# Stepping of paired background generators, and the order and PSUM placement of the state-update matmuls in the GLA/retention chunk loop

A Trainium2 kernel in Tile, reviewed for correctness before it was run.

## The reference

~~~python
import math
import jax, jax.numpy as jnp
from jax import lax
import numpy as np
D_MODEL = 1024
BATCH = 1
SEQ = 512
DEPTH = 2
DEC_BATCH = 8
DEC_SEQ = 4
PAST_LEN = 4096
PAGE_SIZE = 128
N_META = 16
MIX_WIDTH = D_MODEL // 2
GLA_HEADS = 4
GLA_DV = MIX_WIDTH // GLA_HEADS
GLA_DK = GLA_DV // 2
GLA_GATE_RANK = 16
GLA_GATE_NORM = 16.0
GLA_CHUNK = 16
SSM_HEAD_DIM = 64
SSM_HEADS = MIX_WIDTH // SSM_HEAD_DIM
SSM_GROUPS = 2
SSM_STATE = 64
SSM_CONV = 4
SSM_CONV_DIM = MIX_WIDTH + 2 * SSM_GROUPS * SSM_STATE
SSM_CHUNK = 128
RET_HEADS = 4
RET_DV = MIX_WIDTH // RET_HEADS
RET_DK = RET_DV // 2
RET_CHUNK = 128
ROPE_BASE = 10000.0
D_FF = 4 * D_MODEL
ALPHA = (2 * DEPTH) ** 0.25
BETA = (8 * DEPTH) ** -0.25
N_BRANCH = 3
SPLIT_SIZES = (GLA_HEADS * GLA_DK, GLA_HEADS * GLA_DK, MIX_WIDTH, MIX_WIDTH, GLA_GATE_RANK,
               MIX_WIDTH, SSM_CONV_DIM, SSM_HEADS,
               RET_HEADS * RET_DK, RET_HEADS * RET_DK, MIX_WIDTH, MIX_WIDTH,
               N_BRANCH * D_MODEL)
D_IN_PROJ = sum(SPLIT_SIZES)
kernel_name = 'hybrid_gla_ssd_retention_decoder_step'
def layer_norm(x, w, b, eps=1e-5):
    xf = x.astype(jnp.float32)
    mu = jnp.mean(xf, axis=-1, keepdims=True)
    var = jnp.mean(jnp.square(xf - mu), axis=-1, keepdims=True)
    return ((xf - mu) * lax.rsqrt(var + eps) * w + b).astype(x.dtype)
def rms_norm(x, w=None, eps=1e-6):
    xf = x.astype(jnp.float32)
    y = xf * lax.rsqrt(jnp.mean(xf * xf, axis=-1, keepdims=True) + eps)
    if w is not None:
        y = y * w
    return y.astype(x.dtype)
def rotary(x, pos):
    half = x.shape[-1] // 2
    inv_freq = ROPE_BASE ** (-jnp.arange(half, dtype=jnp.float32) / half)
    ang = pos.astype(jnp.float32)[:, None] * inv_freq[None, :]
    cos = jnp.cos(ang)[None, :, None, :]
    sin = jnp.sin(ang)[None, :, None, :]
    xf = x.astype(jnp.float32)
    x1, x2 = xf[..., :half], xf[..., half:]
    return jnp.concatenate([x1 * cos - x2 * sin, x1 * sin + x2 * cos], axis=-1).astype(x.dtype)
def gated_linear_recurrence(q, k, v, g, s0, chunk):
    f32 = jnp.float32
    b, t, h, _ = q.shape
    dv = v.shape[-1]
    n = t // chunk
    scalar_decay = g.shape[-1] == 1
    mask = jnp.tril(jnp.ones((chunk, chunk), dtype=bool))[None, :, :, None, None]
    def blocks(a):
        return a.astype(f32).reshape(b, n, chunk, h, a.shape[-1]).swapaxes(0, 1)
    def step(s, inp):
        qc, kc, vc, gc = inp
        G = jnp.cumsum(gc, axis=1)
        G_end = G[:, -1]
        diff = G[:, :, None] - G[:, None, :]
        decay = jnp.exp(jnp.where(mask, diff, -jnp.inf))
        if scalar_decay:
            att = jnp.einsum('bthk,bshk->btsh', qc, kc) * decay[..., 0]
        else:
            att = jnp.einsum('bthk,bshk,btshk->btsh', qc, kc, decay)
        o = (jnp.einsum('btsh,bshv->bthv', att, vc)
             + jnp.einsum('bthk,bhkv->bthv', qc * jnp.exp(G), s))
        s_new = (jnp.exp(G_end)[..., None] * s
                 + jnp.einsum('bshk,bshv->bhkv', kc * jnp.exp(G_end[:, None] - G), vc))
        return s_new, o
    s_fin, o = lax.scan(step, s0.astype(f32), (blocks(q), blocks(k), blocks(v), blocks(g)))
    o = o.swapaxes(0, 1).reshape(b, t, h, dv)
    return o.astype(v.dtype), s_fin.astype(s0.dtype)
def run_recurrence(q, k, v, g, s0, chunk, prompt):
    if not prompt:
        return gated_linear_recurrence(q, k, v, g, s0, q.shape[1])
    o_meta, s = gated_linear_recurrence(q[:, :N_META], k[:, :N_META], v[:, :N_META],
                                        g[:, :N_META], s0, N_META)
    o_body, s = gated_linear_recurrence(q[:, N_META:], k[:, N_META:], v[:, N_META:],
                                        g[:, N_META:], s, chunk)
    return jnp.concatenate([o_meta, o_body], axis=1), s
def token_mixers(u, pos, state, wl, prompt):
    b, t, _ = u.shape
    f32 = jnp.float32
    dtype = u.dtype
    proj = jnp.einsum('btd,de->bte', u, wl['w_in'])
    offs = np.cumsum(SPLIT_SIZES)[:-1].tolist()
    (gla_q, gla_k, gla_v, gla_r, gla_a, ssm_z, ssm_xbc, ssm_dt,
     ret_q, ret_k, ret_v, ret_g, gate_logits) = jnp.split(proj, offs, axis=-1)
    if prompt:
        s_gla = jnp.zeros((b, GLA_HEADS, GLA_DK, GLA_DV), dtype)
        s_ssm = jnp.zeros((b, SSM_HEADS, SSM_STATE, SSM_HEAD_DIM), dtype)
        conv_buf = jnp.zeros((b, SSM_CONV - 1, SSM_CONV_DIM), dtype)
        s_ret = jnp.zeros((b, RET_HEADS, RET_DK, RET_DV), dtype)
    else:
        s_gla, s_ssm, conv_buf, s_ret = state
    q = gla_q.reshape(b, t, GLA_HEADS, GLA_DK) * (GLA_DK ** -0.5)
    k = gla_k.reshape(b, t, GLA_HEADS, GLA_DK)
    v = gla_v.reshape(b, t, GLA_HEADS, GLA_DV)
    a = jnp.einsum('btr,re->bte', gla_a, wl['w_gla_a2']) + wl['b_gla_a']
    g = (jax.nn.log_sigmoid(a.astype(f32)) / GLA_GATE_NORM).reshape(b, t, GLA_HEADS, GLA_DK)
    o, s_gla_new = run_recurrence(q, k, v, g, s_gla, GLA_CHUNK, prompt)
    y_gla = jax.nn.silu(gla_r) * rms_norm(o, wl['w_gla_norm']).reshape(b, t, MIX_WIDTH)
    xbc_in = jnp.concatenate([conv_buf.astype(dtype), ssm_xbc], axis=1)
    conv_new = xbc_in[:, -(SSM_CONV - 1):]
    cw = wl['conv_w']
    xbc = sum(cw[i] * xbc_in[:, i:i + t] for i in range(SSM_CONV)) + wl['conv_b']
    xbc = jax.nn.silu(xbc)
    xs, bm, cm = jnp.split(xbc, [MIX_WIDTH, MIX_WIDTH + SSM_GROUPS * SSM_STATE], axis=-1)
    dt = jax.nn.softplus(ssm_dt.astype(f32) + wl['dt_bias'])
    a_neg = -jnp.exp(wl['a_log'].astype(f32))
    xh = xs.reshape(b, t, SSM_HEADS, SSM_HEAD_DIM)
    rep = SSM_HEADS // SSM_GROUPS
    bh = jnp.repeat(bm.reshape(b, t, SSM_GROUPS, SSM_STATE), rep, axis=2)
    ch = jnp.repeat(cm.reshape(b, t, SSM_GROUPS, SSM_STATE), rep, axis=2)
    v_ssm = (xh.astype(f32) * dt[..., None]).astype(dtype)
    o, s_ssm_new = run_recurrence(ch, bh, v_ssm, (dt * a_neg)[..., None], s_ssm, SSM_CHUNK, prompt)
    y = o + wl['d_skip'][:, None] * xh
    y = (y.reshape(b, t, MIX_WIDTH) * jax.nn.silu(ssm_z)).reshape(b, t, SSM_GROUPS, MIX_WIDTH // SSM_GROUPS)
    y_ssm = rms_norm(y).reshape(b, t, MIX_WIDTH) * wl['w_ssm_norm']
    q = rotary(ret_q.reshape(b, t, RET_HEADS, RET_DK), pos)
    k = rotary(ret_k.reshape(b, t, RET_HEADS, RET_DK), pos) * (RET_DK ** -0.5)
    v = ret_v.reshape(b, t, RET_HEADS, RET_DV)
    log_gamma = jnp.log1p(-jnp.exp2(-5.0 - jnp.arange(RET_HEADS, dtype=f32)))
    g = jnp.broadcast_to(log_gamma[:, None], (b, t, RET_HEADS, 1))
    o, s_ret_new = run_recurrence(q, k, v, g, s_ret, RET_CHUNK, prompt)
    y_ret = jax.nn.silu(ret_g) * rms_norm(o).reshape(b, t, MIX_WIDTH)
    gates = jax.nn.sigmoid(gate_logits.reshape(b, t, N_BRANCH, D_MODEL))
    merged = (gates[..., 0, :] * jnp.einsum('btm,md->btd', y_gla, wl['w_gla_out'])
              + gates[..., 1, :] * jnp.einsum('btm,md->btd', y_ssm, wl['w_ssm_out'])
              + gates[..., 2, :] * jnp.einsum('btm,md->btd', y_ret, wl['w_ret_out']))
    out = jnp.einsum('btd,de->bte', merged, wl['w_o'])
    return out, (s_gla_new, s_ssm_new, conv_new, s_ret_new)
def run_trunk(x, pos, states, ln_in_w, ln_in_b, layer_w, prompt):
    x = layer_norm(x, ln_in_w, ln_in_b)
    collected = ([], [], [], [])
    for l in range(DEPTH):
        wl = {name: arr[l] for name, arr in layer_w.items()}
        st = None if prompt else tuple(s[l] for s in states)
        mix, new_st = token_mixers(x, pos, st, wl, prompt)
        h = layer_norm(ALPHA * x + mix, wl['ln1_w'], wl['ln1_b'])
        hid = jnp.square(jax.nn.relu(jnp.einsum('btd,df->btf', h, wl['w_ff1']) + wl['b_ff1']))
        ff = jnp.einsum('btf,fd->btd', hid, wl['w_ff2']) + wl['b_ff2']
        x = layer_norm(ALPHA * h + ff, wl['ln2_w'], wl['ln2_b'])
        for store, s in zip(collected, new_st):
            store.append(s)
    return x, tuple(jnp.stack(store) for store in collected)
def setup_inputs(seed: int = 0) -> dict:
    key = jax.random.key(seed)
    ks = jax.random.split(key, 32)
    nrm = jax.random.normal
    f32 = jnp.float32
    dt0 = jnp.exp(jax.random.uniform(ks[15], (DEPTH, SSM_HEADS), minval=math.log(1e-3), maxval=math.log(1e-1)))
    return {
        'x_prompt': nrm(ks[0], (BATCH, SEQ, D_MODEL), f32),
        'x_sample': nrm(ks[1], (DEC_BATCH, DEC_SEQ, D_MODEL), f32),
        'state_gla': nrm(ks[2], (DEPTH, DEC_BATCH, GLA_HEADS, GLA_DK, GLA_DV), f32),
        'state_ssm': 0.1 * nrm(ks[3], (DEPTH, DEC_BATCH, SSM_HEADS, SSM_STATE, SSM_HEAD_DIM), f32),
        'state_conv': nrm(ks[4], (DEPTH, DEC_BATCH, SSM_CONV - 1, SSM_CONV_DIM), f32),
        'state_ret': nrm(ks[5], (DEPTH, DEC_BATCH, RET_HEADS, RET_DK, RET_DV), f32),
        'meta_tokens': nrm(ks[6], (N_META, D_MODEL), f32),
        'ln_in_w': 1.0 + 0.02 * nrm(ks[7], (D_MODEL,), f32),
        'ln_in_b': 0.02 * nrm(ks[8], (D_MODEL,), f32),
        'w_in': nrm(ks[9], (DEPTH, D_MODEL, D_IN_PROJ), f32) * D_MODEL ** -0.5,
        'w_gla_a2': nrm(ks[10], (DEPTH, GLA_GATE_RANK, GLA_HEADS * GLA_DK), f32) * GLA_GATE_RANK ** -0.5,
        'b_gla_a': 0.02 * nrm(ks[11], (DEPTH, GLA_HEADS * GLA_DK), f32),
        'w_gla_norm': 1.0 + 0.02 * nrm(ks[12], (DEPTH, GLA_DV), f32),
        'conv_w': nrm(ks[13], (DEPTH, SSM_CONV, SSM_CONV_DIM), f32) * SSM_CONV ** -0.5,
        'conv_b': 0.02 * nrm(ks[14], (DEPTH, SSM_CONV_DIM), f32),
        'dt_bias': dt0 + jnp.log(-jnp.expm1(-dt0)),
        'a_log': jnp.log(jax.random.uniform(ks[16], (DEPTH, SSM_HEADS), minval=1.0, maxval=16.0)),
        'd_skip': 1.0 + 0.02 * nrm(ks[17], (DEPTH, SSM_HEADS), f32),
        'w_ssm_norm': 1.0 + 0.02 * nrm(ks[18], (DEPTH, MIX_WIDTH), f32),
        'w_gla_out': nrm(ks[19], (DEPTH, MIX_WIDTH, D_MODEL), f32) * (BETA * MIX_WIDTH ** -0.5),
        'w_ssm_out': nrm(ks[20], (DEPTH, MIX_WIDTH, D_MODEL), f32) * (BETA * MIX_WIDTH ** -0.5),
        'w_ret_out': nrm(ks[21], (DEPTH, MIX_WIDTH, D_MODEL), f32) * (BETA * MIX_WIDTH ** -0.5),
        'w_o': nrm(ks[22], (DEPTH, D_MODEL, D_MODEL), f32) * (BETA * D_MODEL ** -0.5),
        'ln1_w': 1.0 + 0.02 * nrm(ks[23], (DEPTH, D_MODEL), f32),
        'ln1_b': 0.02 * nrm(ks[24], (DEPTH, D_MODEL), f32),
        'w_ff1': nrm(ks[25], (DEPTH, D_MODEL, D_FF), f32) * (BETA * D_MODEL ** -0.5),
        'b_ff1': 0.02 * nrm(ks[26], (DEPTH, D_FF), f32),
        'w_ff2': nrm(ks[27], (DEPTH, D_FF, D_MODEL), f32) * (BETA * D_FF ** -0.5),
        'b_ff2': 0.02 * nrm(ks[28], (DEPTH, D_MODEL), f32),
        'ln2_w': 1.0 + 0.02 * nrm(ks[29], (DEPTH, D_MODEL), f32),
        'ln2_b': 0.02 * nrm(ks[30], (DEPTH, D_MODEL), f32),
    }
def reference(x_prompt, x_sample, state_gla, state_ssm, state_conv, state_ret, meta_tokens,
              ln_in_w, ln_in_b, w_in, w_gla_a2, b_gla_a, w_gla_norm, conv_w, conv_b, dt_bias,
              a_log, d_skip, w_ssm_norm, w_gla_out, w_ssm_out, w_ret_out, w_o, ln1_w, ln1_b,
              w_ff1, b_ff1, w_ff2, b_ff2, ln2_w, ln2_b):
    layer_w = {
        'w_in': w_in, 'w_gla_a2': w_gla_a2, 'b_gla_a': b_gla_a, 'w_gla_norm': w_gla_norm,
        'conv_w': conv_w, 'conv_b': conv_b, 'dt_bias': dt_bias, 'a_log': a_log, 'd_skip': d_skip,
        'w_ssm_norm': w_ssm_norm, 'w_gla_out': w_gla_out, 'w_ssm_out': w_ssm_out,
        'w_ret_out': w_ret_out, 'w_o': w_o, 'ln1_w': ln1_w, 'ln1_b': ln1_b,
        'w_ff1': w_ff1, 'b_ff1': b_ff1, 'w_ff2': w_ff2, 'b_ff2': b_ff2,
        'ln2_w': ln2_w, 'ln2_b': ln2_b,
    }
    bp = x_prompt.shape[0]
    meta = jnp.broadcast_to(meta_tokens[None].astype(x_prompt.dtype), (bp, N_META, D_MODEL))
    xp = jnp.concatenate([meta, x_prompt], axis=1)
    pos_p = jnp.arange(xp.shape[1], dtype=jnp.int32)
    yp, (state_gla_prompt, state_ssm_prompt, state_conv_prompt, state_ret_prompt) = run_trunk(
        xp, pos_p, None, ln_in_w, ln_in_b, layer_w, True)
    y_prompt = yp[:, N_META:]
    pos_s = PAST_LEN + jnp.arange(x_sample.shape[1], dtype=jnp.int32)
    y_sample, (state_gla_sample, state_ssm_sample, state_conv_sample, state_ret_sample) = run_trunk(
        x_sample, pos_s, (state_gla, state_ssm, state_conv, state_ret), ln_in_w, ln_in_b, layer_w, False)
    return (y_prompt, y_sample, state_gla_prompt, state_gla_sample, state_ssm_prompt, state_ssm_sample,
            state_conv_prompt, state_conv_sample, state_ret_prompt, state_ret_sample)
_drawn_inputs = setup_inputs
def setup_inputs(seed=0):
    import zlib
    import numpy as np
    out = dict(_drawn_inputs(seed))
    spreads = {}
    factors = {'b_gla_a': 6.393,
     'w_gla_norm': 41.607,
     'd_skip': 32.537,
     'w_ssm_norm': 24.043,
     'b_ff1': 7.983,
     'b_ff2': 2.748}
    for name, (base, spread) in spreads.items():
        noise = np.random.default_rng([zlib.crc32(name.encode()), seed]).standard_normal(out[name].shape)
        drawn = base * np.exp(spread * noise) if base else spread * noise
        out[name] = __import__('jax').numpy.asarray(drawn.astype(out[name].dtype))
    for name, factor in factors.items():
        out[name] = (out[name] * factor).astype(out[name].dtype)
    return out
~~~

## The kernel before

This version passed the check below.

Parts that the change does not touch are left out, as marked.

~~~python
from contextlib import ExitStack
from itertools import cycle
import numpy as np
import concourse.bass as bass
import concourse.tile as tile
from concourse import mybir
from concourse._compat import with_exitstack
F32 = mybir.dt.float32
F32R = mybir.dt.float32r
I32 = mybir.dt.int32
U8 = mybir.dt.uint8
AF = mybir.ActivationFunctionType
ALU = mybir.AluOpType
AX = mybir.AxisListType
PSUM = bass.MemoryType.PSUM
D = 1024
DEPTH = 2
SEQ = 512
NB = 8
NS = 4
NMETA = 16
PAST = 4096
TP = NMETA + SEQ
T = TP + NB * NS
ALPHA = (2 * DEPTH) ** 0.25
KT = D // 128
HALF = NMETA + SEQ // 2
NRAW, NSPLIT, AHEAD = 3, 3, 2
FIRST, WHOLE_O, WHOLE_2 = 8, 3, 3
SOON = 3
WARM = 20, 12, 8
LN_RATES = 2.777, 2.777, 2.777, 2.777, 2.36
RATES = 0.702, 0.858, 0.628
GAP = {'ln0': 5.0, 'ln1': 0.2, 'ln2': 3.2, 'ln3': 1.0, 'lnk': 0.49, 'x0': 0.5, 'x1': 1.0, 'h0g': 0.84, 'h0r': 0.84, 'h1g': 1.5, 'h1r': 1.5, 'hcg': 0.72, 'hcr': 0.72, 'hsg': 2.1, 'hsr': 2.1, 'hug': 0.85, 'hur': 0.85, 'htg': 0.5, 'htr': 0.5, 'ga': 1.25, 'gg': 1.4, 'lv0': 1.0, 'lv1': 1.0, 'lv2': 1.0, 'lv3': 1.0, 'lv4': 1.0, 'lv5': 1.0, 'lv6': 2.5, 'lv7': 1.0, 'lv8': 1.0, 'dc0': 1.0, 'dc1': 3.0, 'rs0': 1.0, 'rs1': 1.0, 's0': 0.6, 's1': 0.8, 'sa': 1.0, 'sb': 0.7, 'sb0': 1.3, 'sc': 1.0, 't0': 2.25, 't1': 0.65, 'tj0': 0.42, 'tj1': 0.4, 't2': 1.6, 't3': 1.0, 'res': 3.0, 'y': 0.5, 'acc': 0.5, 'both': 0.5}
OFF_GQK, OFF_GV, OFF_GR, OFF_GA = 0, 512, 1024, 1536
OFF_Z, OFF_XBC, OFF_DT = 1552, 2064, 2832
OFF_RQK, OFF_RV, OFF_RG, OFF_GATE = 2840, 3352, 3864, 4376
def _const_tables():
# ... lines 39 to 96 left out
    pm[0:64, 8, 0:32] = np.tile(pm[0:32, 2, 0:32], (2, 1))
    pm[0:64, 8, 32:64] = np.tile(pm[0:32, 3, 0:32], (2, 1))
    inv = np.power(np.float32(10000.0), -(np.arange(32, dtype=np.float32) / np.float32(32))).astype(np.float32)
    pos = np.concatenate([np.arange(TP), np.tile(PAST + np.arange(NS), NB)]).astype(np.float32)
    ang = (pos[None, :] * inv[:, None]).astype(np.float32)
    cos, sin = np.cos(ang).astype(np.float32), np.sin(ang).astype(np.float32)
    rot = np.stack([np.tile(cos, (4, 1)), np.concatenate([-sin, sin, -sin, sin], 0)], 1)
    return {"consts": np.ascontiguousarray(np.concatenate(cols, 1)), "masks": pm,
            "rot": np.ascontiguousarray(rot.astype(np.float32))}, off
COFF = _const_tables()[1]
NCONST = sum(n for _, n in COFF.values())
_FEAT = {"gqk": (OFF_GQK, 4), "gv": (OFF_GV, 4), "gr": (OFF_GR, 4), "xbc": (OFF_XBC, 6), "z": (OFF_Z, 4),
         "rqk": (OFF_RQK, 4), "rv": (OFF_RV, 4), "rg": (OFF_RG, 4)}
UNITS = {}
# ... lines 111 to 113 left out
        for _m in range(4):
            _keys += [(_l, "gate", _br, 2 * _m), (_l, "gate", _br, 2 * _m + 1), (_l, "proj", _br, _m)]
    _keys += [(_l, "w_o", m) for m in range(8)]
    for _h in range(2):
        _keys += [(_l, "ff1", _h, m) for m in range(16)] + [(_l, "ff2", _h, m, k) for m in range(8) for k in range(2)]
    for _k in _keys:
        UNITS[_k] = len(UNITS)
_PARS = (("ln1_w", 8), ("ln1_b", 8), ("ln2_w", 8), ("ln2_b", 8), ("b_ff1", 32), ("b_ff2", 8), ("b_gla_a", 2),
         ("w_gla_norm", 1), ("conv_b", 6), ("w_ssm_norm", 4), ("conv_w", 24))
PCOL = {("ln_in_w", 0): 0, ("ln_in_b", 0): 8}
NPAR = 16
for _l in range(DEPTH):
    for _nm, _n in _PARS:
        PCOL[_nm, _l] = NPAR
        NPAR += _n
def _lay_out(inp):
    a = {k: np.asarray(v) for k, v in inp.items()}
    f = a["w_in"].dtype
    def cols(m, c0, n):
        return m[:, c0:c0 + n].reshape(-1, 128, n).transpose(1, 0, 2).reshape(128, -1)
    w = np.empty((len(UNITS), 128, 1024), f)
    outs = ("w_gla_out", "w_ssm_out", "w_ret_out")
    for key, u in UNITS.items():
        l, kind = key[:2]
        if kind in _FEAT:
            w[u] = cols(a["w_in"][l], _FEAT[kind][0] + 128 * key[2], 128)
        elif kind == "gate":
            w[u] = cols(a["w_in"][l], OFF_GATE + D * key[2] + 128 * key[3], 128)
        elif kind == "proj":
            w[u] = cols(a[outs[key[2]]][l], 256 * key[3], 256)
        elif kind == "w_o":
            w[u] = cols(a["w_o"][l], 128 * key[2], 128)
        elif kind == "ff1":
            w[u] = cols(a["w_ff1"][l], 2048 * key[2] + 128 * key[3], 128)
        else:
            r0 = 2048 * key[2] + 1024 * key[4]
            w[u] = cols(a["w_ff2"][l][r0:r0 + 1024], 128 * key[3], 128)
    adt = np.stack([np.concatenate([a["w_in"][l][:, OFF_GA:OFF_GA + 16], a["w_in"][l][:, OFF_DT:OFF_DT + 8]], 1)
                    .reshape(KT, 128, 24).transpose(1, 0, 2) for l in range(DEPTH)])
    tok = np.concatenate([a["meta_tokens"], a["x_prompt"][0], a["x_sample"].reshape(NB * NS, D)], 0)
    x = tok.T.reshape(KT, 128, T).transpose(1, 0, 2)
    par = [None] * NPAR
    for (nm, l), c in PCOL.items():
        v = a[nm] if nm.startswith("ln_in") else a[nm][l]
        for i, row in enumerate(v.reshape(-1, 128)):
            par[c + i] = row
    hpar = np.stack([a["dt_bias"], a["a_log"], a["d_skip"]])
    hist = np.zeros((DEPTH, 128, 6, 59), f)
    hist[..., 3:].reshape(DEPTH, 128, 6, NB, 7)[..., 0:3] = a["state_conv"].reshape(DEPTH, NB, 3, 6, 128).transpose(0, 4, 3, 1, 2)
    out = {"w": w, "adt": adt, "x": x, "par": np.stack(par, 1), "hpar": np.broadcast_to(hpar, (128,) + hpar.shape), "hist": hist,
           "a2": a["w_gla_a2"], "state_gla": a["state_gla"], "state_ssm": a["state_ssm"], "state_ret": a["state_ret"]}
    return {k: np.ascontiguousarray(v) for k, v in out.items()}
_OUTS = [("y", (128, KT, T - NMETA)), ("conv", (DEPTH, 128, 6, 59)), ("state_gla_prompt", (2, 1, 4, 64, 128)),
         ("state_gla_sample", (2, 8, 4, 64, 128)), ("state_ssm_prompt", (2, 1, 8, 64, 64)),
         ("state_ssm_sample", (2, 8, 8, 64, 64)), ("state_ret_prompt", (2, 1, 4, 64, 128)),
         ("state_ret_sample", (2, 8, 4, 64, 128))]
def _collect(r):
    y = r["y"].transpose(2, 1, 0).reshape(T - NMETA, D)
    cv = r["conv"].transpose(0, 3, 2, 1).reshape(DEPTH, 59, 768)
    cs = cv[:, 3:].reshape(DEPTH, NB, 7, 768)[:, :, 4:7]
    return (np.ascontiguousarray(y[:SEQ].reshape(1, SEQ, D)), np.ascontiguousarray(y[SEQ:].reshape(NB, NS, D)),
            r["state_gla_prompt"], r["state_gla_sample"], r["state_ssm_prompt"], r["state_ssm_sample"],
            np.ascontiguousarray(cv[:, None, 0:3]), np.ascontiguousarray(cs), r["state_ret_prompt"], r["state_ret_sample"])
def bc(ap, axis, n):
    u = ap.unsqueeze(axis)
    shape = list(u.shape)
    shape[axis] = n
    return u.to_broadcast(shape)
def sl(a, n=64):
    return slice(n * a, n * a + n)
class Background:
    def __init__(self):
        self.q = []
        self.soon = []
        self.credit = 0.0
        self.rate = 0.0
        self.wait = 0.0
    def add(self, gen):
        self.q.append(gen)
        return gen
    def one(self):
        while self.q:
            try:
                self.wait = next(self.q[0]) or 1.0
                return True
            except StopIteration:
                self.q.pop(0)
        self.wait = 0.0
        return False
    def flush(self):
        while self.soon:
            self.soon.pop(0)()
    def slot(self, weight):
        for _ in range(min(SOON, len(self.soon))):
            self.soon.pop(0)()
        self.credit += self.rate * weight
        while self.credit >= self.wait:
            self.credit -= self.wait
            if not self.one():
                self.credit = 0.0
                return
    def drain(self, gen=None):
        while self.q and (gen is None or gen in self.q):
            if not self.one():
                break
        self.flush()
        self.credit = 0.0
def together(a, b):
    live = [a, b]
    while live:
        for g in list(live):
            try:
                yield GAP["both"] * (next(g) or 1.0)
            except StopIteration:
                live.remove(g)
@with_exitstack
def decoder_step_kernel(ctx: ExitStack, tc: tile.TileContext, I, O):
    nc = tc.nc
    act, dve, pool, pe, sp = nc.scalar, nc.vector, nc.gpsimd, nc.tensor, nc.sync
    def mkpool(name, bufs=1, **k):
        return ctx.enter_context(tc.tile_pool(name=name, bufs=bufs, **k))
    cp = mkpool("const")
    big = mkpool("big")
    wp = mkpool("w", 2)
    tp = mkpool("tmp")
    ps = mkpool("ps", 3, space=PSUM)
    ctx.enter_context(tc.manual_schedule())
    def slab(tag, dt=F32, n=4):
        return big.tile([128, n, T], dt, tag=tag, name=tag)
    def T4(tag, shape, dt=F32, bufs=1):
        return tp.tile(shape, dt, tag=tag, name=tag, bufs=bufs)
    def dps():
        return ps.tile([128, 512], F32, tag="d", name="dps", bufs=3)
    def sps():
        return ps.tile([128, 2, 512], F32, tag="s", name="sps", bufs=1)
    def mps():
        return ps.tile([128, 512], F32, tag="m", name="mps", bufs=3)
    def mm(out, lhsT, rhs, start=True, stop=True):
        pe.matmul(out, lhsT=lhsT, rhs=rhs, start=start, stop=stop)
    def first_part(ap):
        return ap.base_partition() if callable(ap.base_partition) else ap.base_partition
    def transpose(out, in_):
        p, b = in_.shape[0], first_part(in_)
        if first_part(out):
            mm(out, in_, ident[b:b + p, b:b + p])
        else:
            pe.transpose(out, in_=in_, identity=ident[b:b + p, b:b + p])
    def tt(e, out, a, b, op):
        e.tensor_tensor(out=out, in0=a, in1=b, op=op)
    def ts(e, out, a, s1, op0, s2=None, op1=None):
        if op1 is None:
            e.tensor_scalar(out=out, in0=a, scalar1=s1, scalar2=None, op0=op0)
        else:
            e.tensor_scalar(out=out, in0=a, scalar1=s1, scalar2=s2, op0=op0, op1=op1)
    def stt(out, a, s, b, op0, op1):
        dve.scalar_tensor_tensor(out=out, in0=a, scalar=s, in1=b, op0=op0, op1=op1)
    def fn(out, in_, f, **k):
        act.activation(out=out, in_=in_, func=f, **k)
    M, A, S = ALU.mult, ALU.add, ALU.subtract
    XH = big.tile([128, KT, T], F32R, tag="XH", name="XH")
    XL = big.tile([128, KT, T], F32R, tag="XL", name="XL")
    X = slab("X", n=KT)
    ones = cp.tile([128, 128], F32, name="ones")
    dve.memset(ones, 1.0)
    mhalf = cp.tile([128, 10], F32, name="mhalf")
    dve.memset(mhalf, -0.5)
    full = ((0, HALF), (HALF, T - HALF))
    parcol = cp.tile([128, NPAR], F32, name="parcol")
    cst = cp.tile([128, NCONST], F32, name="cst")
    cmf = slab("xbc", n=6).rearrange("p k t -> p (k t)")[:, 0:1152].rearrange("p (n t) -> p n t", n=9)
    hpar = cp.tile([128, 3, 2, 8], F32, name="hpar")
    def warm(n):
        p = mps()
        for _ in range(n):
            mm(p[:, 0:128], ones, ones)
    def load_x(half):
        c0, n = full[half]
        for k in range(0, KT, 2):
            sp.dma_start(out=X[:, k:k + 2, c0:c0 + n], in_=I["x"][:, k:k + 2, c0:c0 + n])
    load_x(0)
    warm(WARM[0])
    sp.dma_start(out=cst[:, 0:128], in_=I["consts"][:, 0:128])
    sp.dma_start(out=parcol, in_=I["par"])
    def load_rest():
        load_x(1)
        sp.dma_start(out=cst[:, 128:], in_=I["consts"][:, 128:])
        sp.dma_start(out=cmf, in_=I["masks"])
        sp.dma_start(out=hpar, in_=I["hpar"])
    def C(name):
        o, n = COFF[name]
        return cst[:, o:o + n]
    def C2(name):
        return C(name).rearrange("p (a t) -> p a t", a=2)
    def par(nm, l, k=0, n=1):
        o = PCOL[nm, l] + k
        return parcol[:, o:o + n]
    ident, mle, mgt = C("ident"), C("mle"), C("mgt")
    cm8 = cp.tile([128, 9, 128], U8, name="cm8")
    mgt_r = cp.tile([128, 128], F32R, name="mgt_r")
    aneg, dsk = hpar[:, 1], hpar[:, 2]
    dsks = cp.tile([64, 2, 4], F32, name="dsks")
    S_h = cp.tile([128, 2, 128], F32, name="S_h")
    S_s = cp.tile([128, 4, 64], F32, name="S_s")
    def prepare():
        dve.tensor_copy(out=cm8, in_=cmf)
        for l in range(DEPTH):
            for nm, n in (("conv_w", 24), ("conv_b", 6), ("w_gla_norm", 1)):
                ts(dve, par(nm, l, 0, n), par(nm, l, 0, n), 0.5, M)
        fn(aneg, aneg, AF.Exp)
        ts(dve, aneg, aneg, -1.0, M)
        for g in range(2):
            dve.tensor_copy(out=dsks[sl(g, 32)], in_=dsk[sl(g, 32), :, 4 * g:4 * g + 4])
        fn(mgt_r, mgt, AF.Copy)
    def rsqrt(y, v):
        tt(pool, y, v, mhalf[0:v.shape[0], 0:v.shape[1]], ALU.pow)
    seq = []
    last_use = []
    place = []
    class Stream:
        def __init__(self):
            self.n_load = 0
            self.n_split = 0
            self.raw = {}
            self.out = {}
            self.held = {}
        def load(self, n):
            while self.n_load < min(n, len(seq)):
                key = seq[self.n_load]
                m, src = (KT * 24, I["adt"][key[0]].rearrange("p k c -> p (k c)")) if key[1] == "adt" else (1024, I["w"][UNITS[key]])
                raw = wp.tile([128, m], F32, tag="raw", name="raw", bufs=NRAW)
# ... lines 344 to 346 left out
        def room(self, now):
            tag, since = place[self.n_split]
            held = self.held.setdefault(tag, [])
            n = NSPLIT if tag is None else 1
            if now < since or len(held) >= n and last_use[held[-n]] >= now:
                return False
            held.append(self.n_split)
            return True
        def ahead(self, now, most=1 << 30):
            most = min(len(seq), most, self.n_split + AHEAD)
            while self.n_split < most and self.room(now):
# ... lines 358 to 361 left out
                if seq[self.n_split][1] == "adt":
                    both = wp.tile([128, KT, 48], F32R, tag="wh", name="wh", bufs=NSPLIT)
                    wh, wl = both[:, :, 0:24], both[:, :, 24:48]
                    raw = raw.rearrange("p (k c) -> p k c", k=KT)
                elif tag in (0, 1):
# ... lines 367 to 369 left out
                elif tag is None:
                    wh = wp.tile([128, m], F32R, tag="wh", name="wh", bufs=NSPLIT)
                    wl = wp.tile([128, m], F32R, tag="wl", name="wl", bufs=NSPLIT)
                else:
                    both = slab(tag, F32R).rearrange("p k t -> p (k t)")
                    wh, wl = both[:, 0:m], both[:, m:2 * m]
                fn(wh, raw, AF.Copy)
                tt(dve, wl, raw, wh.bitcast(F32), S)
                self.out[self.n_split] = (wh, wl) if seq[self.n_split][1] != "adt" else (both.rearrange("p k c -> p (k c)"),)
                self.n_split += 1
                self.load(self.n_split + NRAW - 1)
    bg = Background()
    plan = []
    def item(keys, emit, again=None, where=((None, 0),)):
        idx = again or list(range(len(seq), len(seq) + len(keys)))
        if not again:
            seq.extend(keys)
            last_use.extend([0] * len(keys))
# ... lines 388 to 394 left out
    def twice(lst, between, side=1, tags=(), since=0):
# ... lines 396 to 399 left out
        for h in range(2):
            order = list(range(n)) if h == 0 else list(range(old, n)) + list(range(old))
            while order:
                now = [order.pop(0) for _ in range(min(side, n) if len(order) == n else 1)]
                emits = [lst[i][1] for i in now]
                def emit(ws, emits=emits, h=h):
                    live = [e([w], (h,)) for e, w in zip(emits, ws)]
                    beside[0] = len(live) > 1
                    while live:
                        for g in list(live):
                            try:
                                next(g)
                            except StopIteration:
                                live.remove(g)
                    beside[0] = False
                    yield
                again = [idx[i] for i in now] if h and now[0] >= old else None
                idx.update(zip(now, item([k for i in now for k in lst[i][0]], emit, again, () if again else [next(places) for _ in now])))
            between(h)
    def tiles(lst, first=0, tags=(), since=0):
        if first:
            twice(lst[:first], lambda h: h or ctl(bg.drain), side=2, tags=tags, since=since)
        for keys, emit in lst[first:]:
            item(keys, lambda ws, emit=emit: emit(ws, (0, 1)))
    beside = [False]
    def dense(ws, nk, c, xh, xl, spl, halves, evac, m=128, two=None):
# ... lines 426 to 434 left out
        for h in halves:
            c0, n = spl[h]
            begin, end = two is None or h not in two, two is None or h in two
            p = dps() if begin else two[h]
            for i in range(4):
# ... lines 440 to 455 left out
    def copy_any(out, in_, scale=None):
        flip[0] ^= 1
        if flip[0]:
            fn(out, in_, AF.Copy, scale=1.0 if scale is None else scale)
        elif scale is None:
            dve.tensor_copy(out=out, in_=in_)
        else:
# ... lines 463 to 470 left out
    def norm_gen(sums, c0, n, wn, bn, l, last=False, alone=False, first=False):
# ... lines 472 to 493 left out
        yield GAP["ln2"]
        pb = (dps() if first or alone else mps())[:, 0:n], sps()[:, 0, 0:n]
        for i in range(2):
            for c in range(nc_):
# ... lines 498 to 504 left out
        for s in range(KT + 2):
            if s < KT:
                xk, k = X[:, s, cols], s
                shifts[k] = mps()[:, 0:n]
                fn(shifts[k], pb[1], AF.Identity, scale=par(wn, l, k), bias=par(bn, l, k))
                if alone and k % 3 == 0 or first and k % 2 == 0:
                    tt(dve, xk, xk, pb[0], M)
                else:
                    tt(pool, xk, xk, rsb, M)
            k = s - 1
            if 0 <= k < KT:
                xk = X[:, k, cols]
                stt(xk, xk, par(wn, l, k), shifts.pop(k), M, A)
                m = 2 if alone else 4
                if not last:
                    fn(XH[:, k, cols], xk, AF.Copy)
                elif k % m == m - 1:
                    (sp, act)[not alone and k // m].dma_start(out=O["y"][:, k - m + 1:k + 1, c0 - NMETA:c0 - NMETA + n], in_=X[:, k - m + 1:k + 1, cols])
            k = s - 2
            if 0 <= k and not last:
                tt(dve, XL[:, k, cols], X[:, k, cols], XH[:, k, cols].bitcast(F32), S)
            yield GAP["lnk"]
# ... lines 527 to 540 left out
            plain.pop()
        tt(e2, s2[:, 0], s2[:, 0], s2[:, 1], A)
        yield GAP["x1"]
        yield from norm_gen((plain, (s2[:, 0],)), c0, n, "ln_in_w", "ln_in_b", 0, first=c0 == 0)
    norming = [False]
    class Acc:
        def __init__(self, half, n, apart):
            self.a = [T4(g, [128, 288])[:, 0:n] for g in (("kt", "qh"), ("sm", "xt"))[half]]
            self.sums, self.full = [[a] for a in self.a], False
            self.apart, self.made, self.late = apart, 0, []
        def add(self, xo):
            self.made += 1
            if norming[0]:
                self.late.append(xo)
            else:
                self.take(xo, pool, self.apart and self.made == KT)
        def rest(self):
            while self.late:
                self.take(self.late.pop(0), dve, False)
                yield GAP["acc"]
        def take(self, xo, e, apart):
            n = xo.shape[-1]
            q = th()[:, 0:n] if apart or self.full else self.a[1]
            fn(q, xo, AF.Square)
            if apart:
                for s, a in zip(self.sums, (xo, q)):
                    s.append(a)
            elif self.full:
                tt(e, self.a[0], self.a[0], xo, A)
                tt(e, self.a[1], self.a[1], q, A)
            else:
                e.tensor_copy(out=self.a[0], in_=xo)
                self.full = True
    def row_scales(ss, eps, dim):
        v, r = (T4(g, [128, 10])[0:ss.shape[0], 0:ss.shape[1]] for g in ("fv", "fr"))
        return r, [lambda: ts(dve, v, ss, 1.0 / dim, M, eps, A), lambda: rsqrt(r, v)]
    def sample_rows(tag, q):
        a = T4(tag, [128, 4, 2, 32])
        pool.memset(a, 0.0)
        for h in range(2):
            dve.tensor_copy(out=a[sl(h), :, :, 4 * h:4 * h + 4], in_=q[sl(h), TP:T].rearrange("p (i b t) -> p b i t", i=2, t=4))
        a = a.rearrange("p b i c -> p (b i c)")
        return lambda b, i: a[:, 64 * b + 24 * i:64 * b + 24 * i + 32]
    def by_rows(a, h):
        return a.rearrange("p (b r) -> p b r", b=4)[:, :, 0:16].rearrange("p b (i c) -> p i b c", i=2)[:, :, :, 4 * h:4 * h + 4]
    def by_batch(a):
        return a.rearrange("p (i b t) -> p i b t", i=2, t=4)
    def heads_gen(hp, v, QS, KH, att, attm, atts, decay, decay_s, l, nm, y, yscal):
        meta_o = l == 0
        S0 = []
        for i in range(2):
            S0.append(T4("S1", [128, 4, 128], bufs=2))
            sp.dma_start(out=S0[i], in_=I["state_" + nm][l, 4 * i:4 * i + 4, 2 * hp:2 * hp + 2].rearrange("b h k v -> (h k) b v"))
        St = S_h[:, hp]
        p = mps()
        for r in range(4):
            mm(p[sl(r, 32), 0:128], v[:, 2 * hp + r % 2, TP:T], ident)
        for r in range(4):
            mm(p[sl(r, 32), 128:256], KH[:, TP:T], ident)
        for h2 in range(2):
            mm(p[sl(h2, 32), 256:384], v[:, 2 * hp + h2, 0:32], ident)
        for h2 in range(2):
            mm(p[sl(h2, 32), 384:512], KH[:, 0:32], ident)
        vkm = T4("vh", [64, 256])
        vs = T4("kt", [128, 128])
        ktb = T4("qh", [128, 128])
        fn(vkm, p[0:64, 256:512], AF.Copy)
        fn(vs, p[:, 0:128], AF.Copy)
        tt(dve, ktb.rearrange("p (h k) -> p h k", h=2), p[:, 128:256].rearrange("p (h k) -> p h k", h=2), bc(C("hm"), 2, 64), M)
        qsb = sample_rows("yt", QS)
        yield GAP["h0" + nm[0]]
        def turned(c):
            c0 = NMETA + 128 * c
            p = mps()
            for h2 in range(2):
                transpose(p[:, sl(h2, 128)], v[:, 2 * hp + h2, c0:c0 + 128])
            transpose(p[:, 256:384], KH[:, c0:c0 + 128])
            return p
        def tokens(p):
            vk = T4("xt", [128, 384])
            fn(vk, p[:, 0:384], AF.Copy)
            return vk
        vk = tokens(turned(0))
        if meta_o:
            pm = mps()
        p = mps()
        for h2 in range(2):
            q = slice(32 * h2, 32 * h2 + NMETA)
            if meta_o:
                mm(pm[q, 0:128], attm[q], vkm[q, 0:128])
            mm(p[sl(h2), 0:128], vkm[q, 128 + 64 * h2:192 + 64 * h2], vkm[q, 0:128])
        dve.tensor_copy(out=St, in_=p[:, 0:128])
        ss = T4("gss", [128, 10])
        dve.memset(ss, 1.0)
        if meta_o:
            om = T4("sm", [48, 128])
            pool.memset(om, 0.0)
            for h2 in range(2):
                q = slice(32 * h2, 32 * h2 + NMETA)
                fn(om[q], pm[q, 0:128], AF.Copy)
                sq = T4("sq", [128, 256])
                tt(pool, sq[q, 0:128], om[q], om[q], M)
                dve.tensor_reduce(out=ss[q, 8:9], in_=sq[q, 0:128], axis=AX.X, op=A)
        yield GAP["h1" + nm[0]]
        for c in range(4):
            c0 = NMETA + 128 * c
            pt = turned(c + 1) if c < 3 else None
            po = mps(), mps()
            for h2 in range(2):
                mm(po[h2][:, 0:128], att[:, h2, c], vk[:, sl(h2, 128)], start=True, stop=False)
            for h2 in range(2):
                mm(po[h2][:, 0:128], QS[sl(h2), c0:c0 + 128], St[sl(h2)], start=False, stop=True)
            p = po[1][:, 128:256]
            for h2 in range(2):
                mm(p[sl(h2)], vk[:, 256 + 64 * h2:320 + 64 * h2], vk[:, sl(h2, 128)])
            stt(St, St, decay(c), p, M, A)
            for h2 in range(2):
                fn(att[:, h2, c], po[h2][:, 0:128], AF.Copy)
            sq = T4("sq", [128, 256])
            s3 = sq.rearrange("p (a d) -> p a d", a=2)
            tt(pool, s3, att[:, :, c], att[:, :, c], M)
            dve.tensor_reduce(out=ss[:, 2 * c:2 * c + 2], in_=s3, axis=AX.X, op=A)
            if c < 3:
                vk = tokens(pt)
            yield GAP["hc" + nm[0]]
        sp.dma_start(out=O[f"state_{nm}_prompt"][l, 0, 2 * hp:2 * hp + 2].rearrange("h k v -> (h k) v"), in_=St)
        po = mps()
        mm(po[:, 0:128], atts, vs[0:64], start=True, stop=False)
        for i in range(2):
            for b in range(4):
                mm(po[sl(b, 32), 0:128], qsb(b, i), S0[i][:, b], start=False, stop=(i == 1))
        o = T4("om", [128, 128])
        fn(o, po[:, 0:128], AF.Copy)
        sq = T4("sq", [128, 256])
        tt(pool, sq[:, 0:128], o, o, M)
        dve.tensor_reduce(out=ss[:, 9:10], in_=sq[:, 0:128], axis=AX.X, op=A)
        vm = T4("v", [128, 4, 128])
        tt(pool, vm, bc(vs, 1, 4), bc(C("bq"), 2, 128), M)
        r, steps = row_scales(ss, 1e-6, 128)
        bg.soon += steps
        for c in range(4):
            bg.soon.append(lambda c=c: tt((dve, pool)[c % 2], att[:, :, c], att[:, :, c], bc(r[:, 2 * c:2 * c + 2], 2, 128), M))
        def small_rows():
            ts(dve, o, o, r[:, 9:10], M)
            if meta_o:
                for h2 in range(2):
                    q = slice(32 * h2, 32 * h2 + NMETA)
                    ts(dve, om[q], om[q], r[q, 8:9], M)
        bg.soon.append(small_rows)
        yield GAP["hs" + nm[0]]
        pu = mps(), mps()
        for i in range(2):
            mm(pu[i], ktb[sl(i)], vm[sl(i)].rearrange("p b d -> p (b d)"))
        for i in range(2):
            pv, s0 = pu[i].rearrange("p (b d) -> p b d", b=4), S0[i]
            if decay_s is None:
                stt(s0, s0, C2("gp")[:, hp, 1:2], pv, M, A)
            else:
                for b in range(4):
                    stt(s0[:, b], s0[:, b], decay_s(4 * i + b), pv[:, b], M, A)
            sp.dma_start(out=O[f"state_{nm}_sample"][l, 4 * i:4 * i + 4, 2 * hp:2 * hp + 2].rearrange("b h k v -> (h k) b v"), in_=s0)
        bg.flush()
        p = mps()
        mm(p[:, 0:64], o, C("perm"))
        if meta_o:
            transpose(p[:, 64:112], om)
        yh = y[:, 2 * hp:2 * hp + 2]
        stt(yh[:, :, TP:T], p[:, 0:64].rearrange("p (h t) -> p h t", h=2), yscal, yh[:, :, TP:T], M, M)
        if meta_o:
            stt(yh[:, :, 0:NMETA], p[:, 64:128].rearrange("p (h t) -> p h t", h=2)[:, :, 0:NMETA], yscal, yh[:, :, 0:NMETA], M, M)
        yield GAP["hu" + nm[0]]
        for h2 in range(2):
            p = mps()
            for c in range(4):
                transpose(p[:, sl(c, 128)], att[:, h2, c])
            yc = y[:, 2 * hp + h2, NMETA:TP]
            stt(yc, p, yscal, yc, M, M)
            yield GAP["ht" + nm[0]]
    def gla(l, B):
        qk, v, y, adt = (B[n] for n in ("gqk", "gv", "r", "adt"))
        a2 = B["a2"]
        Xt = slab("X", n=KT)
        Gs, Dt = (Xt[:, 0], Xt[:, 1]), Xt[:, 2]
        Xa, Xb, Xc, QS, KH = (Xt[:, i] for i in range(3, 8))
        rm = T4("t4a", [128, T])
        pool.memset(rm, 1.0)
        pool.memset(rm[:, 0:1], 0.0)
        pool.memset(rm[:, NMETA:TP].rearrange("p (c t) -> p c t", t=128)[:, :, 0:1], 0.0)
        pool.memset(rm[:, TP:T].rearrange("p (c t) -> p c t", t=4)[:, :, 0:1], 0.0)
        tmp = (Xa, Xb)
        mn = (Xc, KH)
        for hp in range(2):
            p = sps()
            for i in range(2):
                mm(p[:, i, 0:280], a2[:, sl(hp, 128)], adt[:, 280 * i:280 * i + 280])
            pv = p[:, :, 0:280]
            b = par("b_gla_a", l, hp)
            two = lambda a: a.rearrange("p (a n) -> p a n", a=2)
            fn(two(tmp[hp]), pv, AF.Abs, bias=b)
            ts(dve, two(mn[hp]), pv, b, A, 0.0, ALU.min)
            yield GAP["ga"]
        yield from ssd_tokens(l, B)
        for hp in range(2):
            fn(tmp[hp], tmp[hp], AF.Exp, scale=-1.0)
        for hp in range(2):
            fn(tmp[hp], tmp[hp], AF.Ln, bias=1.0)
            tt(dve, mn[hp], mn[hp], tmp[hp], S)
            dve.tensor_tensor_scan(out=Gs[hp], data0=rm, data1=mn[hp], initial=0.0, op0=M, op1=A)
        yield GAP["gg"]
        meta_o = l == 0
        def levels(hp, out):
            q, k, G = qk[:, hp], qk[:, 2 + hp], Gs[hp]
            def level(m, Xo):
                lo, hi = (NMETA, TP) if m > 8 else (0, TP) if m > 2 else (0, T)
                bw = lambda a: a[:, lo:hi].rearrange("p (c t) -> p c t", t=2 * m)
                r = bc(bw(G)[:, :, m - 1], 2, m)
                tt(dve, bw(Dt)[:, :, 0:m], r, bw(G)[:, :, 0:m], S)
                tt(dve, bw(Dt)[:, :, m:2 * m], bw(G)[:, :, m:2 * m], r, S)
                fn(Dt[:, lo:hi], Dt[:, lo:hi], AF.Exp, scale=1.0 / 16)
                tt(dve, bw(Xo)[:, :, 0:m], bw(Dt)[:, :, 0:m], bw(k)[:, :, 0:m], M)
                tt(pool, bw(Xo)[:, :, m:2 * m], bw(Dt)[:, :, m:2 * m], bw(q)[:, :, m:2 * m], M)
            att = T4(("t4a", "t4b")[hp], [128, 2, 4, 128])
            att8 = att.rearrange("p a c t -> p (a c) t")
            attm = T4("attm", [48, NMETA], bufs=2)
            atts = T4("atts", [64, 128], bufs=2)
# ... lines 766 to 778 left out
            def small(Xs, Xt, n):
                samp = n >= 2
                if not (meta_o or samp):
                    return
                p = mps()
# ... lines 784 to 863 left out
        yield from levels(0, o0)
        while "gv made" not in B:
            yield
        e0 = decays(0)
# ... lines 868 to 959 left out
    def ssd(l, B):
# ... lines 961 to 968 left out
        EG, EGT = T4("eg", [128, 2, 4, 8]), T4("egt", [128, 4, 4])
# ... lines 970 to 974 left out
        EM = T4("em", [NMETA, 8])
# ... lines 976 to 980 left out
        EGS = T4("egs", [128, 2, 4])
# ... lines 982 to 987 left out
        EGB = T4("egb", [128, 4, 8])
# ... lines 989 to 1018 left out
        for c, (c0, nt, ci) in enumerate(chunks):
            do_o = c > 0 or meta_o
            cols = slice(c0, c0 + nt)
            p = mps()
# ... lines 1023 to 1034 left out
            if do_o:
# ... lines 1036 to 1040 left out
                E = T4("t4a", [128, 2, 4, 128])
                fn(E[0:nt, :, :, 0:nt], pl[0:nt, :, 0:4 * nt].rearrange("p g (h t) -> p g h t", h=4), AF.Exp)
                yield GAP["sa"]
                if prev:
                    last(*prev)
                if not sms:
                    first_ = mps(), mps()
                    scores(cols, nt, first_)
                    sms.append(causal(nt, first_))
                sm = sms.pop()
                for g in range(2):
                    tt((dve, pool)[g], E[0:nt, g, :, 0:nt], E[0:nt, g, :, 0:nt], bc(sm[0:nt, g, 0:nt], 1, 4), M)
                if ci < 3 or c == 0:
                    rr = [steps(128, chunks[c + 1][2], g) for g in range(2)]
                yield GAP["sb"]
# ... lines 1056 to 1058 left out
            def out_of(h0):
                for h in range(h0, h0 + 4):
                    mm(po[0:nt, sl(h)], E[0:nt, h // 4, h % 4, 0:nt], vv[0:nt, sl(h)])
            if do_o:
                pz = mps()
                for i in range(4):
                    transpose(pz[0:nt, sl(i, 128)], z[:, i, cols])
                po = mps()
                out_of(0)
                out_of(4)
# ... lines 1069 to 1087 left out
            if do_o:
                tt(dve, yt[0:nt], yt[0:nt] if c else xd[0:nt], po[0:nt], A)
                if c:
                    tt(pool, yt, yt, xd, A)
# ... lines 1092 to 1144 left out
        E = T4("om", [64, 4, 32])
# ... lines 1146 to 1149 left out
        yield GAP["t1"]
        po = mps()
        for g in range(2):
            r = sl(g, 32)
            for j in range(4):
                mm(po[r, sl(j)], E[r, j], vv[r, sl(j)])
        yt, xd = T4("yt", [64, 256]), T4("sq", [64, 256])
        tt(pool, h4(xd), h4(xs[0:64]), bc(dsks[:, l], 2, 64), M)
        tt(dve, yt, xd, po[0:64, 0:256], A)
        t4a = T4("t4a", [128, 2, 4, 64])
        def masked(j):
# ... lines 1161 to 1245 left out
    def layer(l):
        B = {}
# ... lines 1248 to 1271 left out
        def split_y(br, nm):
            while br and ("used", br - 1) not in B:
                yield
            B["YH"], B["YL"] = slab("gqk", F32R), slab("gv", F32R)
# ... lines 1276 to 1325 left out
        for br in range(3):
# ... lines 1327 to 1338 left out
            for m2 in range(4):
                gt = {}
                for j in range(2):
                    def emit_gate(ws, hs, j=j, gt=gt):
                        def ev(p, h, c0, n):
                            if not gt:
                                gt["t"] = T4("gt", [128, 2, T])
                            fn(gt["t"][:, j, c0:c0 + n], p, AF.Tanh, scale=0.5)
# ... lines 1347 to 1376 left out
        def norm_of(half, wn, bn, last):
# ... lines 1378 to 1380 left out
            bg.add(norm_gen(B["acc", half].sums, c0, n, wn, bn, l, last, half and last))
            if not half:
                bg.add(B["acc", 1].rest())
            bg.rate = LN_RATES[2 * (wn == "ln2_w") + half + 1]
# ... lines 1385 to 1397 left out
        def new_x():
            nonlocal X
            X = B["X"]
# ... lines 1401 to 1461 left out
    for _ in range(7):
        next(first)
    load_rest()
    ws.ahead(0, 2)
# ... lines 1466 to 1476 left out
def kernel(**inputs):
# ... lines 1478 to 1482 left out
    for name, a in arrays.items():
        feed[f"in_{name}"] = a
        I[name] = nc.dram_tensor(f"in_{name}", a.shape, mybir.dt.from_np(a.dtype), kind="ExternalInput").ap()
    for name, shape in _OUTS:
        O[name] = nc.dram_tensor(f"out_{name}", shape, F32, kind="ExternalOutput").ap()
# ... lines 1488 to 1492 left out
~~~

## The change

Two paired background generators should advance in the same round. `together` therefore steps both and yields the sum of their gaps, instead of yielding after each one. In the chunk loop of `heads_gen`, the K·V products for the state update do not depend on `St`, so they are issued before the `QS` by `St` products. They are placed in the unused last 128 columns of the bank that holds the next chunk's transposes, or in a fresh bank for the last chunk.

~~~diff
--- before.py
+++ after.py
@@ -220,13 +220,16 @@
         self.credit = 0.0
 def together(a, b):
     live = [a, b]
     while live:
+        gap = 0.0
         for g in list(live):
             try:
-                yield GAP["both"] * (next(g) or 1.0)
+                gap += GAP["both"] * (next(g) or 1.0)
             except StopIteration:
                 live.remove(g)
+        if gap:
+            yield gap
 @with_exitstack
 def decoder_step_kernel(ctx: ExitStack, tc: tile.TileContext, I, O):
     nc = tc.nc
     act, dve, pool, pe, sp = nc.scalar, nc.vector, nc.gpsimd, nc.tensor, nc.sync
@@ -647,13 +650,13 @@
             pt = turned(c + 1) if c < 3 else None
             po = mps(), mps()
             for h2 in range(2):
                 mm(po[h2][:, 0:128], att[:, h2, c], vk[:, sl(h2, 128)], start=True, stop=False)
+            p = pt[:, 384:512] if pt is not None else mps()[:, 0:128]
+            for h2 in range(2):
+                mm(p[sl(h2)], vk[:, 256 + 64 * h2:320 + 64 * h2], vk[:, sl(h2, 128)])
             for h2 in range(2):
                 mm(po[h2][:, 0:128], QS[sl(h2), c0:c0 + 128], St[sl(h2)], start=False, stop=True)
-            p = po[1][:, 128:256]
-            for h2 in range(2):
-                mm(p[sl(h2)], vk[:, 256 + 64 * h2:320 + 64 * h2], vk[:, sl(h2, 128)])
             stt(St, St, decay(c), p, M, A)
             for h2 in range(2):
                 fn(att[:, h2, c], po[h2][:, 0:128], AF.Copy)
             sq = T4("sq", [128, 256])
~~~

## The check

The check is the build for the chip, then a run in the instruction-level simulator with its race detector on. The run must end, and the outputs must be finite and agree with the reference within bounds. The ways it can end:

A. it passes
B. a data race: two accesses to the same memory (SBUF, PSUM or DRAM) that nothing orders, a PSUM bank conflict among them
C. a semaphore race: a wait that different increments can meet, or an increment or clear that is not ordered with a wait and can change what the wait sees
D. deadlock or hang: instructions wait on each other for ever, whether the build finds the cycle, the simulator stops, or the run times out
E. NaN or inf turns up in an output or on the way
F. wrong values: finite, but they differ from the reference by more than the check allows
G. a read of memory that was never written or still holds another tile's data, or an access out of bounds
H. the build refuses the kernel: no space, an operand or instruction that the hardware rules do not allow, or a check of the builder such as low-precision accumulation
I. the chip stops the program with an error

## The review, before the run

**PSUM slots, tag "m" (3 banks).**
- For c = 0, 1, 2 the live tiles are `pt`, `po[0]` and `po[1]`, which is three as before. The update now uses columns 384:512 of `pt`, and `turned` fills only 0:384, so nothing overlaps.
- For c = 3 `pt` is None. The demand rises from two tiles to three through `mps()[:, 0:128]`, which still fits.
- All three are consumed before `yield GAP["hc" + nm[0]]`: `stt` reads `p`, the two `fn` copies read `po`, and `tokens(pt)` reads `pt`. `heads_gen` holds no "m" tile across a yield.
- The remaining risk is a partner in `together` that holds one "m" bank across exactly the c = 3 round. A partner holding one during c = 0..2 would already have deadlocked the old version. The relative order a, b, a, b is unchanged. Part of the partner code is not shown, so this cannot be fully closed.

**Accumulation groups.**
- `po[h2]` opens with `start=True, stop=False` and is closed by the `QS` product with `start=False`. The matmuls now issued in between go to another bank. By the Trainium skill's PSUM page, a starting matmul clears written-bits only in its own 2 KiB bank and written quadrants, so both partial sums survive.
- In `pt`'s bank the update does clear the bits of the finished transposes. Data stays, and nothing later accumulates onto columns 0:384. `tokens(pt)` reads correct values.
- The two update matmuls write partitions 0:64 and 64:128, which are disjoint quadrants.

**Collisions inside the bank.**
- The `QS` products use different row halves, and their outputs remain in separate banks `po[0]` and `po[1]`.
- The update matmuls contract over all 128 rows and use different column tiles.
- DVE (`stt`) and ACT (`tokens`) both read `pt`'s bank. It is one tile, so Tile orders same-bank accesses. The old code had the same DVE/ACT pair on `po[1]`.

**State ordering.**
- `stt(St, St, decay(c), p, M, A)` still follows both reads of `St` in program order, so each chunk's output uses the old state.
- `vk` is read by the update before `tokens(pt)` rewrites tag "xt".
- `att[:, h2, c]` is read by the first matmul pair and overwritten only by the later copy.

**Uninitialised reads.** `stt` reads 128 × 128 of `p`, and the two matmuls write all of it. A sliced temporary from `mps()` is already used in the same way in `norm_gen`.

**`together`.**
- A generator that stops adds nothing. If both stop in one round, `gap` is 0 and the loop ends without a yield. A live generator always adds a positive value through `or 1.0`, so no round spins silently.
- Total cost is unchanged. The first generator's step falls at the same credit as before, and the second's comes earlier by at most half of the first's gap. No step becomes later, so foreground code that reuses a slab behind the background sees it finished no later.
- An earlier second step could read a foreground result not yet emitted. The shift is about one credit, and the visible `"gv made"` wait covers `v`. Hidden guards for `y` cannot be confirmed.

**`bg.soon`.**
- After the `hs` step seven deferred closures are queued: two scale steps, four multiplies and `small_rows`. The partner may now step before any of them runs.
- `drain` already steps generators without popping `soon`. `heads_gen` calls `bg.flush()` before it uses `o`, `om` or the scaled `att`. Queue order is kept, so tags "fv" and "fr" are first written in the same order.

**Numerics.** The same fp32 products are summed in the same order within each output. Only issue order and location change.

The place that deserves the least trust is the extra "m" bank at c = 3 together with the tighter pairing in `together`. A partner holding a bank there would make the build report a slot deadlock.

Chances: A 86%, B 2%, C 1%, D 5%, E 1%, F 2%, G 2%, H 1%, I 0%.

Forecast: A

## The result

The version passed the check. It also gave the right result on a Trainium2 chip.

## An earlier try

An earlier version of this change deadlocked:

~~~text
DeadlockException: Deadlock detected!
Tile raw_2138 (needed by I-2139, InstDMACopy from kernel.py::347) is waiting for a slot of tag 'raw' (without tag= or offset=, a tile's tag is its name) of pool 'w' (bufs=3); all of that tag's slots are held by raw_1752, raw_1855, raw_2034.
Tile mps_1980 (needed by I-1981, InstMatmult from kernel.py::255) is waiting for a slot of tag 'm' of pool 'ps' (bufs=3); all of that tag's slots are held by mps_1972, mps_1976, mps_1977.
If the tiles on a line above must be live at the same time, raise bufs= for their tag or give some of them another tag.
  line 1491, in kernel: with tile.TileContext(nc) as tc:
~~~

From that version to this one:

~~~diff
--- before.py
+++ after.py
@@ -645,19 +645,19 @@
                 tt(pool, sq[q, 0:128], om[q], om[q], M)
                 dve.tensor_reduce(out=ss[q, 8:9], in_=sq[q, 0:128], axis=AX.X, op=A)
         yield GAP["h1" + nm[0]]
         for c in range(4):
             c0 = NMETA + 128 * c
             pt = turned(c + 1) if c < 3 else None
             po = mps(), mps()
             for h2 in range(2):
                 mm(po[h2][:, 0:128], att[:, h2, c], vk[:, sl(h2, 128)], start=True, stop=False)
-            p = mps()[:, 0:128]
+            p = pt[:, 384:512] if pt is not None else mps()[:, 0:128]
             for h2 in range(2):
                 mm(p[sl(h2)], vk[:, 256 + 64 * h2:320 + 64 * h2], vk[:, sl(h2, 128)])
             for h2 in range(2):
                 mm(po[h2][:, 0:128], QS[sl(h2), c0:c0 + 128], St[sl(h2)], start=False, stop=True)
             stt(St, St, decay(c), p, M, A)
             for h2 in range(2):
                 fn(att[:, h2, c], po[h2][:, 0:128], AF.Copy)
             sq = T4("sq", [128, 256])
             s3 = sq.rearrange("p (a d) -> p a d", a=2)
~~~

## Which parts matter

Each of these was run through the same check:

- the change without its part at lines 224 to 229 (from `for g in list(live):`) of the kernel before: passed the check
- the change without its part at lines 651 to 655 (from `for h2 in range(2):`) of the kernel before: passed the check

## Why

**Slots of tag "m", three banks.** This is the riskiest place, and the earlier try decides it. In trips c = 0, 1 and 2 the live tiles are `pt` and the two of `po = mps(), mps()`. The passing line `p = pt[:, 384:512] if pt is not None else mps()[:, 0:128]` adds none. At c = 3 `pt` is None, so the fresh bank is the third. The loop's peak stays at three, as before.

The earlier try wrote `p = mps()[:, 0:128]` on every trip. In code order the holders come first: `pt` is mps_1972, its three transposes take 1973 to 1975, `po` is mps_1976 and mps_1977, and the first product pair is 1978 and 1979. The waiter comes next: mps_1980, needed by I-1981, the first update matmul. That numbering fits a trip with a `pt`, so c < 3.

The waiter needs a bank from one of those three. Their last readers, the `fn` copies of `po` and `tokens(pt)`, come later in the code. The copies need the closing `QS` products, which follow the waiter on TensorE. `tokens(pt)` writes a new "xt" tile, and the waiting update matmuls still have to read the old one. No holder can release. The `raw` line of the report is most likely a consequence, with weight splits queued behind the stall on ACT and DVE; no run isolates it.

**The open sums in `po`.** They stay open with `start=True, stop=False` while the update matmuls run. Those now write another bank, so the closing `start=False` products still add. Had the update moved up but stayed in `po[1][:, 128:256]`, its starting matmul would have cleared the written-bits of that bank and its quadrants, by the Trainium skill's PSUM page. On a chip the `QS` product of h2 = 1 would then overwrite the `att` product and give wrong values (not run).

**Contents of `pt`'s bank.** `turned` fills columns 0:384 and the update takes 384:512. Starting the update there clears bits, not data, and nothing later accumulates into 0:384. Columns 256:384 would have destroyed the transposed `KH` before `tokens(pt)` copied it (not run).

**State.** `stt(St, St, decay(c), p, M, A)` still follows both `QS` products, so each chunk's output reads the old state. Placed before them it would give outputs from the new state (not run).

**`together`.** Each round steps the same generators in the same order and yields the sum of the gaps. Only the second step moves earlier, by half of the first generator's gap. `if gap:` suppresses the empty yield of a round in which every live generator stops.

**Runs with a part left out.** The old `together` with the new loop passed, and so did the new `together` with the old loop. Neither half needs the other to be correct.

**Not settled.** No run gives a time, so the gain is not shown. The bodies of `ssd` and `levels` are partly left out, and no call of `together` is shown. That no partner holds an "m" bank across the c = 3 trip, and that no earlier step reads something not yet emitted, rests on the passing runs rather than on visible lines.

## On a chip

This version also gave the right result on a Trainium2 chip, so for that run nothing stays open about values. A simulator pass alone would leave real timing open. Whether the reordering saves time on the chip is shown by nothing here.

## The review in hindsight

The forecast was right. The deciding step was the bank count: `pt`, `po[0]` and `po[1]` are live for c = 0, 1, 2, the update lies inside `pt`, and c = 3 rises from two tiles to three. The earlier try confirms that this was the right thing to count, since one more tile per trip deadlocked, with that tag among the two that the report names.

The remark that the update's start clears bits but not data in `pt`'s bank, and the separation of the open `po` groups from the update, closed the written-bits part of the wrong-value risk.

The review singled out c = 3, with reason: it is the one trip whose demand the change raises. One thing was left unsaid. In the trips c = 0 to 2 a separate tile for `p` would be the fourth, and the review did not say that borrowing `pt`'s spare columns is what keeps those trips legal. The doubts about left-out partner code were fairly marked as open.

## What to carry to other kernels

When a PSUM product is moved earlier, count the live tiles of its tag on every kind of trip, the last one included, before giving it a tile of its own; here a fourth tile against three banks deadlocked the build. Spare columns of a bank that is live anyway take no further slot; check that its finished data is only read afterwards, that no accumulation group is open in the same bank and quadrants, and that other engines' accesses to that bank are ordered against the new writes. A starting matmul clears written-bits for its whole bank in those quadrants, so keep it out of a bank whose sum is still open in those quadrants.
